# A change to a kernel

A Trainium2 kernel in raw Bass. Each change is traced through the code before it is run; then its result is given, and at the end why.

## The inputs

From the reference program:

~~~python
D_MODEL = 2048
BATCH = 1
SEQ = 256
DEPTH = 2
CHUNK = 64
N_MIXERS = 2
N_GDN_LAYERS = (DEPTH + 1) // 2
N_S5_LAYERS = DEPTH // 2
GDN_K_HEADS = 16
GDN_V_HEADS = 32
GDN_HEAD_K = 128
GDN_HEAD_V = 128
GDN_CONV = 4
GDN_KEY_DIM = GDN_K_HEADS * GDN_HEAD_K
GDN_VAL_DIM = GDN_V_HEADS * GDN_HEAD_V
GDN_CONV_DIM = 2 * GDN_KEY_DIM + GDN_VAL_DIM
GDN_PROJ_DIM = GDN_CONV_DIM + GDN_VAL_DIM + 2 * GDN_V_HEADS
S5_GROUP_CH = 16
S5_GROUPS = D_MODEL // S5_GROUP_CH
S5_STATE = 64
FF_DIM = 4 * D_MODEL
PLE_DIM = 256
NORM_EPS = 1e-6
L2_EPS = 1e-6
kernel_name = 'hybrid_gdn_s5_stream_encoder'
~~~

The reference program's inputs, by name, type and shape:

~~~text
x: float32 [1, 256, 2048]
p: float32 [2, 1, 256, 256]
norm_mix: float32 [2, 2048]
norm_mlp: float32 [2, 2048]
norm_ple: float32 [2, 2048]
norm_final: float32 [2048]
gdn_w_in: float32 [1, 2048, 12352]
gdn_conv_w: float32 [1, 4, 8192]
gdn_a_log: float32 [1, 32]
gdn_dt_bias: float32 [1, 32]
gdn_o_norm: float32 [1, 128]
gdn_w_out: float32 [1, 4096, 2048]
s5_w_in: float32 [1, 2048, 2048]
s5_lam_re: float32 [1, 128, 64]
s5_lam_im: float32 [1, 128, 64]
s5_log_step: float32 [1, 128]
s5_b_re: float32 [1, 128, 64, 16]
s5_b_im: float32 [1, 128, 64, 16]
s5_c_re: float32 [1, 128, 16, 64]
s5_c_im: float32 [1, 128, 16, 64]
s5_d: float32 [1, 2048]
s5_w_out: float32 [1, 2048, 4096]
mlp_w_up: float32 [2, 2048, 8192]
mlp_w_down: float32 [2, 8192, 2048]
ple_w_proj: float32 [2, 256, 2048]
ple_w_gate: float32 [2, 2048, 2048]
~~~

## The kernel

This version passes the check below. Parts that the changes do not touch are left out, as marked.

~~~python
import math
from contextlib import ExitStack
import concourse.bass as bass
from concourse import mybir
ALU = mybir.AluOpType
ACT = mybir.ActivationFunctionType
F32 = mybir.dt.float32
F32R = mybir.dt.float32r
def span(x, n):
    return slice(x, x + n) if isinstance(x, int) else bass.ds(x, n)
P = 128
NT = 256
D = 2048
KT = D // P
FF = 4 * D
KH = 16
QUARTERS = 4
QK = KT // QUARTERS
EPS = 1e-6
MAGIC = 12582912.0
C_ID, C_ONE, C_U, C_SAME, C_M16, C_L1, C_L2, C_HALF, C_T, C_PAR = 0, 128, 256, 384, 512, 640, 768, 896, 1152, 1408
C_EPS = 1414
V_MIX, V_MLP, V_PLE, V_FIN, V_D = 0, 32, 64, 96, 112
H_BETA, H_NGC, H_BHALF, H_BEXP, H_KD, H_COLS = 0, 4, 8, 12, 14, 16
GDN_CHUNKS = 6 * KH
LAM_PARAMS, N_PARAMS, SIDE_PARAMS = 4, 6, 10
UNITS = 32
TWO_PI_EXACT = 2 * math.pi
TWO_PI = 6.283185
PI_BELOW = 3.1415925
TP1, TP2 = 6.28125, 2029 / 2 ** 20
TP3 = 2 * math.pi - TP1 - TP2
class Sems:
    def __init__(self, nc, ctx):
        self._nc, self._ctx, self._made = nc, ctx, {}
    def __call__(self, name):
        if name not in self._made:
            self._made[name] = self._ctx.enter_context(self._nc.semaphore(name))
        return self._made[name]
def trunk(nc, t, out):
    with ExitStack() as ctx:
        S = Sems(nc, ctx)
        def sb(name, shape, dt=F32, scope=ctx):
            return scope.enter_context(nc.sbuf_tensor(name, shape, dt))
        bank = [ctx.enter_context(nc.psum_tensor(f"bank{i}", [P, 512], F32)) for i in range(8)]
# ... lines 46 to 89 left out
        def gs(name, shape, dt=F32):
            return sb(name, shape, dt, g1)
# ... lines 92 to 107 left out
        T = [gs(f"T{i}", [P, 4, P]) for i in range(4)]
# ... lines 109 to 117 left out
        def ls(name, shape, dt=F32):
            return sb(name, shape, dt, g2)
# ... lines 120 to 158 left out
        h_dram = nc.dram_tensor("h_scratch", (P, KT, NT), F32, kind="Internal").ap()
        gc_dram = nc.dram_tensor("gc_scratch", (2, KH, 2 * P), F32, kind="Internal").ap()
        b_dram = nc.dram_tensor("b_scratch", (UNITS, P, 512), F32, kind="Internal").ap()
        c_dram = nc.dram_tensor("c_scratch", (UNITS, P, 4, P), F32, kind="Internal").ap()
        r_dram = nc.dram_tensor("r_scratch", (UNITS, P, 2, P), F32, kind="Internal").ap()
        k_dram = nc.dram_tensor("k_scratch", (UNITS * 64, 224), F32, kind="Internal").ap()
        u_dram = nc.dram_tensor("u_scratch", (KT, P, NT), F32, kind="Internal").ap()
# ... lines 166 to 173 left out
        w_s5o_d = t["s5_w_out"][0].rearrange("(kt p) n -> p kt n", p=P)
        plan, n0, t0 = {}, GDN_CHUNKS, GDN_CHUNKS
        shapes = [("gout", 8, 4, 2)]
        for l in range(2):
# ... lines 178 to 182 left out
        for name, rounds, chunks, tiles in shapes:
            plan[name] = (n0, t0, rounds, chunks, tiles)
            n0 += rounds * chunks
            t0 += rounds * tiles
        N_CHUNKS = n0
        def landed_before(n):
            if n < GDN_CHUNKS:
                return n // 3 + 1
            m = n - GDN_CHUNKS
            return m // 4 + 1 + (GDN_CHUNKS // 3 if m % 4 < 3 else 0)
        def raw_slot(n):
            return n % 3 if n < GDN_CHUNKS else (n - GDN_CHUNKS) % 4
        def gc_rows(r):
            at = gc_dram[:, r, :] if isinstance(r, int) else gc_dram[:, span(r, 1), :].rearrange("b o q -> b (o q)")
            return at.unsqueeze(0).to_broadcast([P, 2, 2 * P])
        def load(sp, slot, src, split_done):
            if split_done is not None:
                sp.wait_ge(S("lo_ready"), split_done)
            sp.dma_start(raw[slot][:, :].rearrange("p (k n) -> p k n", k=KT), src).then_inc(S(f"raw_landed{slot}"), 16)
        def split_hi(eng, n, q, slot, landed, reused=True, par=None, later=0):
            if q == 0:
                eng.wait_ge(S(f"raw_landed{slot}"), 16 * landed)
            if reused:
                eng.wait_ge(S("weights_used"), 4 * n - 7 + q + later)
            c = slice(q * QK * P, (q + 1) * QK * P)
            eng.activation(w_hi[par][:, c], raw[slot][:, c], ACT.Copy).then_inc(S("hi_ready"), 1)
        def split_lo(eng, n, q, slot, par):
            eng.wait_ge(S("hi_ready"), 4 * n + q + 1)
            c = slice(q * QK * P, (q + 1) * QK * P)
            eng.tensor_tensor(w_lo[par][:, c], raw[slot][:, c], w_hi[par][:, c].bitcast(F32),
                              ALU.subtract).then_inc(S("lo_ready"), 1)
        def multiply(eng, n, q, par, tpar, rhs, k0=0, kend=KT, tile_free=None, last=False):
            if tile_free is not None:
                eng.wait_ge(S("acc_freed"), tile_free)
            eng.wait_ge(S("lo_ready"), 4 * n + q + 1)
            a = acc[tpar]
            for i in range(QK):
                kt = q * QK + i
                w = slice(kt * P, (kt + 1) * P)
                eng.matmul(a[:, :], w_hi[par][:, w], rhs[:, k0 + kt, :], start=(k0 + kt == 0), stop=False)
                mm = eng.matmul(a[:, 0:NT], w_lo[par][:, w], rhs[:, k0 + kt, 0:NT], start=False,
                                stop=(k0 + kt == kend - 1))
            mm.then_inc(S("weights_used"), 1)
        def half_copy(eng, n_end, tau, par, first=False, later=0):
            eng.wait_ge(S("weights_used"), 4 * n_end + later)
            if not first:
                eng.wait_ge(S("acc_freed"), tau - 1)
            eng.activation(half[:, par, :], acc[par][:, NT:2 * NT], ACT.Copy).then_inc(S("half_copied"), 1)
        def sum_halves(eng, tau, par, dst):
            eng.wait_ge(S("half_copied"), tau + 1)
            eng.tensor_tensor(dst, acc[par][:, 0:NT], half[:, par, :], ALU.add).then_inc(S("acc_freed"), 1)
        def norm_feed_scalar(eng, k, tile, gain, updated):
            eng.wait_ge(S("h_updated"), updated)
            first = isinstance(tile, int) and tile == 0
            eng.wait_ge(S("sq_summed"), tile + (KT * k + (2 if first else 1)))
            eng.activation(sqb[:, 0 if first else 1, :], h[:, span(tile, 1), :], ACT.Square).then_inc(S("squared"), 1)
            if gain is not None:
                norm_hi(eng, tile, gain)
        def norm_hi(eng, tile, gain):
            eng.activation(act[:, span(tile, 1), 0:NT], h[:, span(tile, 1), :], ACT.Copy,
                           scale=vec[:, span(tile + gain, 1)]).then_inc(S("norm_hi"), 1)
        def norm_lo(eng, k, tile, gain):
            eng.wait_ge(S("norm_hi"), tile + (KT * k + 1))
            eng.scalar_tensor_tensor(act[:, span(tile, 1), NT:2 * NT], h[:, span(tile, 1), :], vec[:, span(tile + gain, 1)],
                                     act[:, span(tile, 1), 0:NT].bitcast(F32), ALU.mult, ALU.subtract).then_inc(S("act_ready"), 1)
        def norm_add(eng, k, tile):
            if isinstance(tile, int) and tile == 0:
                return
            eng.wait_ge(S("squared"), tile + (KT * k + 1))
            eng.wait_ge(S("sq_summed"), tile + (KT * k + 1))
            eng.tensor_tensor(sqb[:, 0, :], sqb[:, 0, :], sqb[:, 1, :], ALU.add).then_inc(S("sq_summed"), 1)
        def norm_sum(eng, k):
            eng.wait_ge(S("sq_summed"), KT * (k + 1) + 1)
            eng.matmul(F[:, 0:NT], ones, sqb[:, 0, :], start=True, stop=True).then_inc(S("sq_summed"), 1)
        def norm_root(eng, k):
            eng.wait_ge(S("sq_summed"), 2 + KT * (k + 1))
            eng.activation(rms[:, :], F[:, 0:NT], ACT.Sqrt, scale=1.0 / D, bias=eps[:, 0:1]).then_inc(S("rms_root"), 1)
        def norm_scale(eng, k):
            eng.wait_ge(S("rms_root"), k + 1)
            eng.reciprocal(rms[:, :], rms[:, :]).then_inc(S("rms_ready"), 1)
            eng.wait_ge(S("rms_ready"), k + 1)
        def s5_rounds(eng, tile):
            for j in range(4):
                tile(0, j)
            with eng.Fori(1, 3) as i:
                for j in range(4):
                    tile(i, j)
            for j in range(4):
                tile(3, j)
        def ahead(i, j, d):
            return not isinstance(i, int) or 0 <= 4 * i + j + d < KT
        norm_of, h_done, upd = {}, {}, 0
# ... lines 275 to 282 left out
        K_FINAL, H_FINAL = k, upd
# ... lines 284 to 292 left out
        def idx(x, n=1):
            return slice(x, x + n) if isinstance(x, int) else bass.ds(x, n)
        def one_of(d, v):
            return d[v] if isinstance(v, int) else d[bass.ds(v, 1)][0]
        def s5_weights(eng, m):
            n0 = plan["s5in"][0]
            if m < KT:
                src = w_s5i_d[:, :, m * P:(m + 1) * P]
            else:
                j = m - KT
                src = w_s5o_d[:, :, (j % 2) * D + (j // 2) * P:(j % 2) * D + (j // 2 + 1) * P]
            load(eng, m % 4, src, 4 * (n0 + m) - 12)
        block = ctx.enter_context(nc.Block())
        @block.sync
        def _(sp):
# ... lines 308 to 328 left out
                col = 8192 + 256 * (KH - 1) + P * c
                load(sp, n % 3, w_in_d[:, :, col:col + P], 4 * (n - 2))
            def gout_src(i, j):
                return w_gout_d[j % 2][:, :, span(i * 256 + (j // 2) * P, P)] if not isinstance(i, int) else \
                    w_gout_d[j % 2][:, :, (2 * i + j // 2) * P:(2 * i + j // 2 + 1) * P]
            for j in range(4):
                n = GDN_CHUNKS + j
                if j == 3:
                    sp.wait_ge(S("mid_lo"), 1 + KH)
                    sp.wait_ge(S("h_saved"), 16)
                    sp.dma_start(h[:, :, :], h_dram).then_inc(S("h_loaded"), 16)
                load(sp, j, gout_src(0, j), 4 * (n - 2))
            def s5_parameters(v):
                if not isinstance(v, int) or v:
                    sp.wait_ge(S("spread"), v)
                for ri, nm in enumerate(("re", "im")):
                    sp.dma_start(b_in[:, ri, :, :], one_of(t[f"s5_b_{nm}"][0].rearrange(
                        "(c r g) p e -> c (g p) r e", g=2, r=2), v)).then_inc(S("bc_in"), 16)
                    sp.dma_start(c_in[0:64, ri, :], one_of(t[f"s5_c_{nm}"][0].rearrange(
                        "(c g) e p -> c (g e) p", g=4), v)).then_inc(S("bc_in"), 16)
                sp.dma_start(d_in[0:64, 0:1], one_of(t["s5_d"][0].rearrange("(c p o) -> c p o", p=64, o=1), v),
                             allow_slow_non_contiguous=True).then_inc(S("bc_in"), 16)
            def store_u(ct, j):
                sp.wait_ge(S("u_ready"), ct + 1)
                sp.dma_start(one_of(u_dram, ct), u[:, j % 2, :, :].rearrange("p t c -> p (t c)")).then_inc(S("u_saved"), 16)
            def load_uf(ct, j):
                if not isinstance(ct, int) or ct >= 4:
                    sp.wait_ge(S("y_done"), ct - 3)
                sp.wait_ge(S("u_saved"), ct * 16 + 16)
                src = one_of(u_dram, ct).rearrange("(a g) (t c) -> t g a c", g=32, t=4)
                for back in range(4):
                    sp.dma_start(uf[32 * back:32 * back + 32, j % 4, :, :], src[3 - back]).then_inc(S(f"u_in{j % 4}"), 16)
            def s5_tile(i, j):
                ct = i * 4 + j
                if ahead(i, j, 2):
                    store_u(ct + 2, j)
                    load_uf(ct + 2, j + 2)
            def sub_loads(name, i, j):
                n0 = plan[name][0]
                col = lambda step, off: span(i * step + off, P) if not isinstance(i, int) else slice(i * step + off, i * step + off + P)
                if name == "gout":
                    src = gout_src(i, j)
                elif name[:2] == "up":
                    src = w_up_d[int(name[2])][:, :, col(512, int(name[3]) * 4096 + j * P)]
                elif name[:4] == "down":
                    src = w_down_d[int(name[4])][2 * int(name[5]) + j % 2][:, :, col(256, (j // 2) * P)]
                elif name[:3] == "ple":
                    l = int(name[3])
                    src = w_gate_d[l][:, :, col(512, j * P)]
                elif name == "s5in":
                    src = w_s5i_d[:, :, col(512, j * P)]
                else:
                    src = w_s5o_d[:, :, col(256, (j % 2) * D + (j // 2) * P)]
                load(sp, j, src, i * 16 + (4 * (n0 + j) - (12 if name != "gout" else 8)))
                if name[:3] == "ple":
                    if l or not isinstance(i, int) or j >= 2:
                        sp.wait_ge(S("projected"), i * 4 + (16 * l + j - 1))
                    sp.dma_start(wp[:, j % 2, :, :], w_pp_d[l][:, :, col(512, j * P)]).then_inc(S(f"wp_in{j % 2}"), 16)
                if name in unit_of and j == 2:
                    s5_parameters(i + unit_of[name])
            for name, (n0, t0, rounds, chunks, tiles) in plan.items():
                first = 0
                if name == "ple0":
                    first = 1
                    for j in range(4):
                        sub_loads(name, 0, j)
                        if j == 1:
                            sp.wait_ge(S("C_ready"), UNITS)
                            sp.dma_start(pn[:, :, :], t["p"][0][0].rearrange("(b p) e -> p b e", p=P)).then_inc(S("p_in"), 16)
                if name == "s5in":
                    for j in range(4):
                        sub_loads(name, 0, j)
                    sp.wait_ge(S("b_saved"), 32 * UNITS)
                    sp.wait_ge(S("c_saved"), 16 * UNITS)
                    sp.wait_ge(S("k_saved"), 16 * UNITS)
                    for m in (4, 5):
                        s5_weights(sp, m)
                    for ct in range(2):
                        store_u(ct, ct)
                        load_uf(ct, ct)
                    s5_rounds(sp, s5_tile)
                    continue
                if name in ("gout", "s5out"):
                    first = 1
                with sp.Fori(first, rounds) as i:
                    for j in range(4):
                        sub_loads(name, i, j)
                if name == "s5out":
                    sp.wait_ge(S("s5_lo"), 1 + KT)
                    sp.dma_start(pn[:, :, :], t["p"][1][0].rearrange("(b p) e -> p b e", p=P)).then_inc(S("p_in"), 16)
            for i in range(8):
                sp.wait_ge(S("row_ready"), i + 1)
                sp.dma_start(out[0].rearrange("(b p) d -> b p d", p=P)[i % 2][:, (i // 2) * 512:(i // 2 + 1) * 512],
                             row_out[i]).then_inc(S(f"stored{i % 2}"), 16)
            for a in range(2):
                sp.wait_ge(S(f"stored{a}"), 64)
        @block.tensor
        def _(pe):
            for name in ("sq_summed", "sq_summed"):
                pe.sem_inc(S(name), 1)
            def turn_x(src, again):
                for g in range(8):
                    bk = (C, Dk, E, F)[g % 4]
                    if g >= 4:
                        pe.wait_ge(*((S("h0_ready"), g - 3) if again else (S("act_ready0"), 2 * (g - 4) + 2)))
                    for a in range(2):
                        for b in range(2):
                            mm = pe.transpose(bk[:, a * NT + b * P:a * NT + (b + 1) * P],
                                              src[:, b, (2 * g + a) * P:(2 * g + a + 1) * P], ident)
                    mm.then_inc(S("x_turned"), 1)
# ... lines 439 to 457 left out
            def ba_turn():
                pe.wait_ge(S("ba_out"), 2)
                for b in range(2):
                    for half_ in range(2):
                        mm = pe.matmul(A[:, b * 64:(b + 1) * 64], ba_out[:, half_ * NT + b * P:half_ * NT + (b + 1) * P],
                                       cf[:, 15, :], start=(half_ == 0), stop=(half_ == 1))
                mm.then_inc(S("ba_done"), 1)
            def squared_lengths(r):
                pe.wait_ge(S("sq_ready"), r + 1)
                pe.matmul(Dk[:, :], ones, sq[:, :, :].rearrange("p m q -> p (m q)"), start=True, stop=True).then_inc(S("ssum"), 1)
            def key_products(r):
                pe.wait_ge(S("qkn_ready"), r + 1)
                for b in range(2):
                    mm = pe.matmul(F[:, b * P:(b + 1) * P], kq[:, 1, b, :], kq[:, 1, b, :], start=True, stop=True)
                mm.then_inc(S("kk_done"), 1)
# ... lines 473 to 493 left out
            def four(bk, lhs, rhs, name, turn_=False):
                for m in range(4):
                    if turn_:
                        mm = pe.transpose(bk[:, m * P:(m + 1) * P], lhs[:, m, :], ident)
                    else:
                        mm = pe.matmul(bk[:, m * P:(m + 1) * P], lhs[:, m, :], rhs[:, m, :], start=True, stop=True)
                mm.then_inc(S(name), 1)
# ... lines 501 to 611 left out
            def head(r, last):
                for s in range(24):
                    if s < 8 or not last:
                        c, q = s // 4, s % 4
                        n = 6 * r + 4 + c
                        multiply(pe, n, q, c % 2, c % 2, act, tile_free=n - 1 if q == 0 else None)
                    if s == 16 and not last:
                        squared_lengths(r + 1)
                    core(r, s)
                    if s == 21 and not last:
                        key_products(r + 1)
# ... lines 623 to 625 left out
            def turn_p(l):
                pe.wait_ge(S("p_in"), 16 * (l + 1))
                for e in range(2):
                    for b in range(2):
                        mm = pe.transpose(E[:, e * NT + b * P:e * NT + (b + 1) * P], pn[:, b, e * P:(e + 1) * P], ident)
                mm.then_inc(S("p_turned"), 1)
            def turn_c(v):
                pe.wait_ge(S("c_spread"), v + 1)
                if not isinstance(v, int) or v:
                    pe.wait_ge(S("c_copied"), v)
                for e in range(2):
                    mm = pe.transpose(A[:, e * P:(e + 1) * P], c_blk[:, e, :, :].rearrange("p g q -> p (g q)"), ident)
                mm.then_inc(S("c_turned"), 1)
# ... lines 639 to 655 left out
            def state_inputs(ct, i, j):
                pe.wait_ge(S(f"u_in{j}"), i * 64 + 64)
                pe.wait_ge(S(f"b_in{j % 2}"), i * 32 + 16 * (j // 2 + 1))
                if ahead(i, j, -2):
                    pe.wait_ge(S("rotated_in"), ct - 1)
                for a in range(4):
                    for ri in range(2):
                        mm = pe.matmul((A, B)[j % 2][:, (2 * a + ri) * 64:(2 * a + ri + 1) * 64], m_b[:, j % 2, a, ri, :],
                                       uf[:, j, a, :], start=True, stop=True)
                mm.then_inc(S("v_done"), 1)
            def outputs(ct, i, j):
                pe.wait_ge(S(f"c_in{j % 2}"), i * 160 + 80 * (j // 2 + 1))
                pe.wait_ge(S("x_ready"), ct + 1)
                if not isinstance(ct, int) or ct >= 2:
                    pe.wait_ge(S("z_ready"), ct - 1)
                for a in range(4):
                    dst = (C, Dk)[j % 2][:, a * 64:(a + 1) * 64]
                    later = (C, Dk)[j % 2][:, a * 64 + 1:(a + 1) * 64]
                    pe.matmul(dst, m_t[:, j % 2, a, :], uf[:, j, a, :], start=True, stop=False)
                    pe.matmul(later, m_c[:, j % 2, a, 0, :], x[:, j % 2, 0, a, 0:63], start=False, stop=False)
                    mm = pe.matmul(later, m_c[:, j % 2, a, 1, :], x[:, j % 2, 1, a, 0:63], start=False, stop=True)
                mm.then_inc(S("y_done"), 1)
            def by_channel(ct, j):
                pe.wait_ge(S("z_ready"), ct + 1)
                if not isinstance(ct, int) or ct >= 2:
                    pe.wait_ge(S("s5_lo"), ct)
                for t_ in range(4):
                    for a in range(4):
                        mm = pe.matmul((E, F)[j % 2][32 * a:32 * a + 32, t_ * 64:(t_ + 1) * 64], ident[:, 32 * t_:32 * t_ + 32],
                                       z5[:, j % 2, a * 64:(a + 1) * 64], start=True, stop=True)
                mm.then_inc(S("z_turned"), 1)
            def back_one(i, j):
                return (i, j - 1) if j else (i - 1, 3)
            def s5_out_early(c, q):
                n0, t0 = plan["s5out"][0:2]
                pe.wait_ge(S("s5_lo"), 1 + QK * (q + 1))
                multiply(pe, n0 + c, q, c, c, mid, tile_free=t0 + c - 1 if q == 0 else None)
            def s5_in_tile(i, j):
                n0, t0 = plan["s5in"][0:2]
                ct = i * 4 + j
                state_inputs(ct, i, j)
                for q in range(QUARTERS):
                    if ahead(i, j, 3):
                        multiply(pe, ct + (n0 + 3), q, (j + 1) % 2, (j + 1) % 2, act, tile_free=ct + (t0 + 2) if q == 0 else None)
                    elif q < 2:
                        s5_out_early(*((0, 0), (0, 1), (1, 0), (1, 1), (0, 2), (1, 2))[2 * (j - 1) + q])
                    if q == 0 and ahead(i, j, -1):
                        outputs(ct - 1, *back_one(i, j))
                    if q == 1 and ahead(i, j, -2):
                        by_channel(ct - 2, j)
            for name, (n0, t0, rounds, chunks, tiles) in plan.items():
                if name[:3] == "ple":
                    if name == "ple1":
                        turn_p(1)
                        pe.wait_ge(S("pT_ready"), 2)
                if name == "s5in":
                    for q in range(QUARTERS):
                        pe.wait_ge(S("act_ready"), 1 + KT * norm_of[name] + QK * (q + 1))
                        multiply(pe, n0, q, 0, 0, act, tile_free=t0 - 1 if q == 0 else None)
                        if q == 1:
                            norm_sum(pe, norm_of[name])
                    for c in (1, 2):
                        for q in range(QUARTERS):
                            multiply(pe, n0 + c, q, c % 2, c % 2, act, tile_free=t0 + c - 1 if q == 0 else None)
                    s5_rounds(pe, s5_in_tile)
                    outputs(KT - 1, 3, 3)
                    for ct in (KT - 2, KT - 1):
# ... lines 723 to 726 left out
                def product_round(i):
                    for j in range(2 if name == "s5out" and isinstance(i, int) else 0, 4):
                        n = i * 4 + (n0 + j)
                        two = tiles == 2
                        tj = j // 2 if two else j
                        tau = i * tiles + (t0 + tj)
                        for q in range(QUARTERS):
                            if name in norm_of and j == 0 and isinstance(i, int):
# ... lines 735 to 739 left out
                            multiply(pe, n, q, j % 2, tj % 2, act if tiles == 4 and name != "s5out" else mid,
                                     k0=KT * (j % 2) if two else 0, kend=2 * KT if two else KT,
                                     tile_free=tau - 1 if q == 0 and (not two or j % 2 == 0) else None)
                            if q == 1 and name in norm_of and j == 0 and isinstance(i, int):
                                norm_sum(pe, norm_of[name])
# ... lines 745 to 777 left out
        def _(se):
# ... lines 779 to 781 left out
            def link(ins):
                link_n[0] += 1
                ins.then_inc(S("scalar_setup"), 1)
                se.wait_ge(S("scalar_setup"), link_n[0])
                return ins
            def A_(dst, src, f=ACT.Copy, **kw):
                return se.activation(dst, src, f, **kw)
# ... lines 789 to 851 left out
            A_(ga[:, 11, :], ga[:, 11, :], ACT.Exp).then_inc(S("setup_functions"), 1)
            def gate_tanh(n, par, src, ready, v_ready, first=False):
                se.wait_ge(S(ready), v_ready)
                if not first:
                    se.wait_ge(S("gated"), n - 1)
                A_(tanh[:, par, :], src, ACT.Tanh, scale=0.5).then_inc(S("tanh_ready"), 1)
            fl = lambda a: a[:, :, :].rearrange("p m q -> p (m q)")
            def squares(r, gated):
                se.wait_ge(S("gated"), gated)
                A_(fl(sq), y[:, 0:2, :].rearrange("p a n -> p (a n)"), ACT.Square).then_inc(S("sq_ready"), 1)
            def inverse_lengths(r, o_too):
                se.wait_ge(S("ssum"), r + 1)
                A_(fl(rn), Dk[:, :], ACT.Ln, scale=0.25, bias=eps[:, 0:1]).then_inc(S("lengths_read"), 1)
                if o_too:
                    o_lengths(r - 1)
                se.wait_ge(S("lengths_read"), r + 1)
                A_(fl(rn), fl(rn), ACT.Exp, scale=-0.5).then_inc(S("qk_inverse"), 1)
                if o_too:
                    o_inverse(r - 1)
            def o_lengths(r):
                se.wait_ge(S("osum_done"), r + 1)
                A_(fl(orn), E[:, :], ACT.Ln, scale=1.0 / (128 * 128), bias=eps[:, 0:1]).then_inc(S("o_log"), 1)
            def o_inverse(r):
                se.wait_ge(S("o_log"), r + 2)
                A_(fl(orn), fl(orn), ACT.Exp, scale=-0.5).then_inc(S("o_inverse"), 1)
# ... lines 877 to 1026 left out
            def splits(i, name, j):
                n0, t0, rounds, chunks, tiles = plan[name]
                s = (j + 1) % 4
                n = i * 4 + (n0 + j + 1)
                first_out = name == "s5out" and isinstance(i, int)
                if first_out and j == 0:
                    return
                for q in range(QUARTERS):
                    split_hi(se, n, q, s, i + landed_before(n0 + j + 1), par=(j + 1) % 2,
                             later=q if first_out and j == 1 and q >= 2 else 0)
            def tile_post(name, i, j, tj):
# ... lines 1038 to 1047 left out
                elif name == "s5out" and j % 2:
                    se.wait_ge(S("acc_freed"), tau + 1)
                    A_(tanh[:, 1, :], summed[:, 1, :], ACT.Tanh, scale=0.5).then_inc(S("glu_tanh"), 1)
                if name in feeds and (name != "s5out" or j % 2):
# ... lines 1052 to 1054 left out
            def unit_out(v):
# ... lines 1056 to 1063 left out
                se.wait_ge(S("C_ready"), v + 1)
                se.dma_start(one_of(c_dram, v), c_pow[:, :, :, 32:160].rearrange("p a r q -> p (a r) q")).then_inc(S("c_saved"), 16)
                se.wait_ge(S("b_copied"), v + 1)
                se.dma_start(one_of(b_dram, v), b_out[:, :]).then_inc(S("b_saved"), 16)
            def kernel_out(v):
                se.wait_ge(S("K_ready"), v + 1)
                se.dma_start(k_dram[idx(v * 64, 64)], k_out[0:64, :]).then_inc(S("k_saved"), 16)
            def c_turned_out(v):
                se.wait_ge(S("c_turned"), v + 1)
                if not isinstance(v, int) or v:
                    se.wait_ge(S("c_saved"), v * 16)
                A_(c_pow[:, :, :, 0:32].rearrange("p a r q -> p r a q"),
                   A[:, 0:NT].rearrange("p (r q) -> p r q", r=2)[:, :, 0:64].rearrange("p r (a q) -> p r a q", a=2)
                   ).then_inc(S("c_copied"), 1)
            def rotations(v):
                se.wait_ge(S("turns_ready"), v + 1)
                if not isinstance(v, int) or v:
                    se.wait_ge(S("b_saved"), v * 32)
                fl2 = lambda a: a.rearrange("p a n -> p (a n)")
                A_(fl2(r_out[:, 0, :, :]), fl2(chunk_turns[:, :, :]), ACT.Abs).then_inc(S("turn_sized"), 1)
                A_(fl2(r_out[:, 1, :, :]), fl2(chunk_turns[:, :, :]), ACT.Sin, scale=TWO_PI)
                se.wait_ge(S("turn_sized"), v + 1)
                A_(fl2(r_out[:, 0, :, :]), fl2(r_out[:, 0, :, :]), ACT.Sin, scale=-TWO_PI,
                   bias=tcol[:, 5:6]).then_inc(S("rot_made"), 1)
                se.wait_ge(S("rot_made"), v + 1)
                se.dma_start(one_of(r_dram, v), r_out[:, :, :, :].rearrange("p s a n -> p s (a n)")).then_inc(S("b_saved"), 16)
            def s5_unit(i, name, j):
                v = i + unit_of[name]
                if j == 0 and (not isinstance(v, int) or v):
                    unit_out(v - 1)
                if j == 1:
                    c_turned_out(v)
                if j == 2:
                    rotations(v)
                    if not isinstance(v, int) or v:
                        kernel_out(v - 1)
            def gelu(step, ct, j):
                if step == 0:
                    se.wait_ge(S("y_done"), ct + 1)
                    if not isinstance(ct, int) or ct:
                        se.wait_ge(S("z_ready"), ct)
                    A_(gl[:, 0, :], (C, Dk)[j % 2][:, 0:NT], ACT.Square, scale=math.sqrt(0.044715)).then_inc(S("gelu_sq"), 1)
                elif step == 1:
                    se.wait_ge(S("gelu_arg"), ct + 1)
                    A_(gl[:, 0, :], gl[:, 1, :], ACT.Tanh, scale=math.sqrt(2 / math.pi)).then_inc(S("gelu_tanh"), 1)
            def s5_hi(ct, i, j):
                se.wait_ge(S("z_turned"), ct + 1)
                A_(mid[:, idx(ct), 0:NT].rearrange("p o (c t) -> p (o c) t", t=4), (E, F)[j % 2][:, 0:NT].rearrange("p (t c) -> p c t", t=4),
                   scale=0.5).then_inc(S("s5_hi"), 1)
            def back(i, j, d):
                return (i, j - d) if j >= d else (i - 1, j - d + 4)
            def s5_tile(i, j):
                n0, t0 = plan["s5in"][0:2]
                ct = i * 4 + j
                if ahead(i, j, 2):
                    half_copy(se, ct + (n0 + 3), ct + (t0 + 2), j % 2)
                if ct + 6 < KT + 4:
                    s5_weights(se, ct + 6)
                for q in range(QUARTERS):
                    if ahead(i, j, 2):
                        split_hi(se, ct + (n0 + 4), q, j, i + landed_before(n0 + j + 4), par=j % 2)
                    if q == 2 and ahead(i, j, -1):
                        gelu(0, ct - 1, (j + 3) % 4)
                if ahead(i, j, -1):
                    gelu(1, ct - 1, (j + 3) % 4)
                if ahead(i, j, -2):
                    s5_hi(ct - 2, *back(i, j, 2))
# ... lines 1131 to 1187 left out
        def _(gp):
# ... lines 1189 to 1214 left out
            TT = gp.tensor_tensor
            done = [0]
            def step(ins, v=0, first=0):
                ins.then_inc(S("pool_step"), 1)
                done[0] += 1
                gp.wait_ge(S("pool_step"), v * UNIT_STEPS + first + done[0])
            UNIT_STEPS = 16
# ... lines 1222 to 1250 left out
            BASE = done[0]
# ... lines 1252 to 1323 left out
            def kernel_diagonal(v):
                gp.wait_ge(S("k_copied"), v + 1)
                TT(k_out[0:64, 96:128], k_out[0:64, 96:128], d_blk[0:64, :], ALU.add).then_inc(S("K_ready"), 1)
                gp.wait_ge(S("K_ready"), v + 1)
# ... lines 1328 to 1331 left out
            def load_b(ct, i, j):
                gp.dma_start(m_b[:, j % 2, :, :, :].rearrange("p (h a) r q -> p h (a r q)", h=2),
                             b_dram[idx(ct * 2, 2)].rearrange("h p x -> p h x")).then_inc(S(f"b_in{j % 2}"), 16)
            def load_r(ct, j):
                for h in range(2):
                    gp.dma_start(m_r[:, j % 2, :, 2 * h:2 * h + 2, :].rearrange("p s a n -> p s (a n)"),
                                 one_of(r_dram, ct * 2 + h)).then_inc(S(f"r_in{j % 2}"), 16)
            def load_c(ct, j):
                gp.dma_start(m_c[:, j % 2, :, :, :].rearrange("p (h a) r q -> p h (a r q)", h=2),
                             c_dram[idx(ct * 2, 2)].rearrange("h p x q -> p h (x q)")).then_inc(S(f"c_in{j % 2}"), 16)
                rows_ = k_dram[idx(ct * P, P)].rearrange("(a g) k -> g a k", g=32)
                for back in range(4):
                    gp.dma_start(m_t[32 * back:32 * back + 32, j % 2, :, :],
                                 rows_[:, :, 32 * back:32 * back + P]).then_inc(S(f"c_in{j % 2}"), 16)
# ... lines 1346 to 1353 left out
            gp.wait_ge(S("h_updated"), 1 + h_done["s5in"])
            def s5_tile(i, j):
                ct = i * 4 + j
                a = j % 2
                if ahead(i, j, -1):
                    gp.wait_ge(S("x_ready"), ct)
                gp.wait_ge(S("scanned"), ct + 1)
                gp.tensor_tensor(x_sin[:, :, :, :], st[:, :, :, :], m_r[:, a, 1, :, :].unsqueeze(2).to_broadcast([P, 4, 2, 64]),
                                 ALU.mult).then_inc(S("st_read"), 1)
                gp.wait_ge(S("st_read"), ct + 1)
                gp.wait_ge(S("x_turned_by_cos"), ct + 1)
                if ahead(i, j, -1):
                    gp.wait_ge(S("y_done"), ct)
                gp.tensor_tensor(x[:, a, 0, :, :], x_cos[:, :, 0, :], x_sin[:, :, 1, :], ALU.subtract)
                gp.tensor_tensor(x[:, a, 1, :, :], x_cos[:, :, 1, :], x_sin[:, :, 0, :], ALU.add).then_inc(S("x_ready"), 1)
                if ahead(i, j, 2):
                    load_b(ct + 2, i, j)
                    load_r(ct + 2, j)
                if ahead(i, j, 1):
                    load_c(ct + 1, j + 1)
            s5_rounds(gp, s5_tile)
        @block.vector
        def _(ve):
# ... lines 1377 to 1379 left out
            def link(ins):
                link_n[0] += 1
                ins.then_inc(S("vector_setup"), 1)
                ve.wait_ge(S("vector_setup"), link_n[0])
            TT, TS, STT = ve.tensor_tensor, ve.tensor_scalar, ve.scalar_tensor_tensor
# ... lines 1385 to 1494 left out
            link(TS(onorm[:, :], onorm[:, :], 0.5 * 128 ** -0.5, None, ALU.mult))
            def gate(n, par, dst):
                ve.wait_ge(S("tanh_ready"), n + 1)
                STT(dst, tanh[:, par, :], 1.0, dst, ALU.add, ALU.mult).then_inc(S("gated"), 1)
            def take(n, j):
                sum_halves(ve, n, n % 2, pre[:, j, 3:NT + 3])
            def conv(hd, n, j):
                fi = 4 * hd + j
                tile = (hd, hd + 16, 2 * hd + 32, 2 * hd + 33)[j]
                at = span(tile, 1) if not isinstance(tile, int) else slice(tile, tile + 1)
                ve.tensor_copy(conv_f[:, j, :].unsqueeze(2), conv_w[:, :, at]).then_inc(S("taps_ready"), 1)
                ve.wait_ge(S("acc_freed"), n + 1)
                ve.wait_ge(S("taps_ready"), fi + 1)
                TS(y[:, j, :], pre[:, j, 0:NT], conv_f[:, j, 0:1], None, ALU.mult).then_inc(S("tap_added"), 1)
                for k in range(1, 4):
                    ve.wait_ge(S("tap_added"), 3 * fi + k)
                    ins = STT(y[:, j, :], pre[:, j, k:k + NT], conv_f[:, j, k:k + 1], y[:, j, :], ALU.mult, ALU.add)
                    ins.then_inc(S("tap_added" if k < 3 else "conv_done"), 1)
            def gate(n, par, dst):
                ve.wait_ge(S("tanh_ready"), n + 1)
                STT(dst, tanh[:, par, :], 1.0, dst, ALU.add, ALU.mult).then_inc(S("gated"), 1)
            fl = lambda a: a[:, :, :].rearrange("p m q -> p (m q)")
            def scalars(r):
                at = span(r, 1) if not isinstance(r, int) else slice(r, r + 1)
                ve.tensor_copy(hs[:, :].unsqueeze(1), gt[:, at, :]).then_inc(S("hs_ready"), 1)
            def unit_qk(r):
                ve.wait_ge(S("qk_inverse"), r + 1)
                STT(fl(qkn), y[:, 0:2, :].rearrange("p a n -> p (a n)"), 0.5, fl(rn), ALU.mult,
                    ALU.mult).then_inc(S("qkn_ready"), 1)
            def key_matrix(r):
                ve.wait_ge(S("kk_done"), r + 1)
                ve.wait_ge(S("dec_ready"), r + 1)
                ve.wait_ge(S("hs_ready"), r + 1)
                for m in range(4):
                    b = m // 2
                    last = STT(Mp[:, m, :], F[:, b * P:(b + 1) * P], hs[:, H_BETA + m:H_BETA + m + 1], dec[:, m, :],
                               ALU.mult, ALU.mult)
                last.then_inc(S("M_ready"), 1)
                ve.wait_ge(S("M_ready"), r + 1)
                TT(Pm[:, :, :], Mp[:, :, :], M16N.unsqueeze(1).to_broadcast([P, 4, P]), ALU.mult).then_inc(S("P_ready"), 1)
# ... lines 1535 to 1642 left out
            def head(r, last):
                for s in range(24):
                    if s < 8 or not last:
                        m = 5 + s // 4
                        split_lo(ve, 6 * r + m, s % 4, 0 if last and m == 6 else m % 3, m % 2)
                    if s == 19 and not last:
                        unit_qk(r + 1)
                    core(r, s)
                    around(r, s, last)
            with ve.Fori(0, KH - 1) as r:
                head(r, False)
            head(KH - 1, True)
            def times_rms(tau, a, count):
                ve.wait_ge(S("acc_freed"), tau + 1)
                TT(summed[:, a, :], summed[:, a, :], rms[:, :], ALU.mult).then_inc(S("scaled"), 1)
                ve.wait_ge(S("scaled"), count)
            def tile_post(name, i, j, tj):
                n0, t0, rounds, chunks, tiles = plan[name]
                tau = i * tiles + (t0 + tj)
                a = tj % 2
                if name[:2] == "up":
                    tile = 32 * (2 * int(name[2]) + int(name[3])) + j + 1
                    sum_halves(ve, tau, a, summed[:, a, :])
                    times_rms(tau, a, i * 4 + (scaled_before[name] + j + 1))
                    ve.wait_ge(S("hidden_lo"), i * 4 + max(tile - 1, 1))
                    STT(normed[:, a, :], summed[:, a, :], 0.0, summed[:, a, :], ALU.max, ALU.mult).then_inc(S("hidden"), 1)
# ... lines 1669 to 1671 left out
                elif name[:3] == "ple":
                    sum_halves(ve, tau, a, summed[:, a, :])
                    times_rms(tau, a, i * 4 + (scaled_before[name] + j + 1))
                    ct = i * 4 + (16 * int(name[3]) + j)
                    ve.wait_ge(S("projected"), ct + 1)
# ... lines 1677 to 1682 left out
                elif name == "s5out":
                    if not a:
                        ve.wait_ge(S("glu_ready"), 1 + i * 2 + j // 2)
                    sum_halves(ve, tau, a, summed[:, a, :])
                    if a:
                        pair = i * 2 + j // 2
# ... lines 1689 to 1694 left out
                else:
                    ve.wait_ge(S("h_updated"), 1 + i * 2 + (h_done[name] + tj))
                    sum_halves(ve, tau, a, summed[:, a, :])
                    ve.wait_ge(S("acc_freed"), tau + 1)
                    hv = h[:, span(i * 2 + tj, 1), :]
                    TT(hv, hv, summed[:, a, :], ALU.add).then_inc(S("h_updated"), 1)
                if name in feeds and feeds[name][1] is not None and (name != "s5out" or j % 2):
                    norm_lo(ve, feeds[name][0], i * 2 + j // 2, feeds[name][1])
                    norm_add(ve, feeds[name][0], i * 2 + j // 2)
                if name[:3] == "ple" and not (isinstance(i, int) and i * 4 + j < 2):
                    norm_add(ve, feeds[name][0], i * 4 + (j - 1))
            def gelu(step, ct, j):
                if step == 0:
                    ve.wait_ge(S("gelu_sq"), ct + 1)
                    STT(gl[:, 1, :], gl[:, 0, :], 1.0, (C, Dk)[j % 2][:, 0:NT], ALU.add, ALU.mult).then_inc(S("gelu_arg"), 1)
                else:
                    ve.wait_ge(S("gelu_tanh"), ct + 1)
                    if not isinstance(ct, int) or ct >= 2:
                        ve.wait_ge(S("z_turned"), ct - 1)
                    STT(z5[:, j % 2, :], gl[:, 0, :], 1.0, (C, Dk)[j % 2][:, 0:NT], ALU.add, ALU.mult).then_inc(S("z_ready"), 1)
            def s5_lo(ct, j):
                ve.wait_ge(S("s5_hi"), ct + 1)
                tok = lambda a: a.rearrange("p o (c t) -> p (o c) t", t=4)
                STT(tok(mid[:, idx(ct), NT:2 * NT]), (E, F)[j % 2][:, 0:NT].rearrange("p (t c) -> p c t", t=4), 0.5, tok(mid[:, idx(ct), 0:NT]).bitcast(F32), ALU.mult,
                    ALU.subtract).then_inc(S("s5_lo"), 1)
            def input_ready(ct, tau, par):
                sum_halves(ve, tau, par, summed[:, par, :])
                ve.wait_ge(S("acc_freed"), tau + 1)
                if not isinstance(ct, int) or ct >= 2:
                    ve.wait_ge(S("u_saved"), ct * 16 - 16)
                by_turn = lambda a: a.rearrange("p (c t) -> p t c", t=4)
                TT(u[:, par, :, :], by_turn(summed[:, par, :]), by_turn(rms[:, :]), ALU.mult).then_inc(S("u_ready"), 1)
            def s5_tile(i, j):
                n0, t0 = plan["s5in"][0:2]
                ct = i * 4 + j
                a = j % 2
                split = lambda q: split_lo(ve, ct + (n0 + 4), q, j, j % 2) if ahead(i, j, 2) else None
                cos, sin = (m_r[:, a, k, :, :].unsqueeze(2).to_broadcast([P, 4, 2, 64]) for k in range(2))
                if ahead(i, j, 2):
                    input_ready(ct + 2, ct + (t0 + 2), j % 2)
                split(0)
                ve.wait_ge(S("v_done"), ct + 1)
                ve.wait_ge(S(f"r_in{a}"), i * 64 + 32 * (j // 2 + 1))
                V = (A, B)[a][:, :].rearrange("p (a r c) -> p a r c", a=4, r=2)
                TT(in_cos[:, :, :, :], V, cos, ALU.mult)
                TT(in_sin[:, :, :, :], V, sin, ALU.mult).then_inc(S("rotated_in"), 1)
                split(1)
                ve.wait_ge(S("rotated_in"), ct + 1)
                if ahead(i, j, -1):
                    ve.wait_ge(S("st_read"), ct)
                TT(st[:, :, 0, :], in_cos[:, :, 0, :], in_sin[:, :, 1, :], ALU.add)
                TT(st[:, :, 1, :], in_cos[:, :, 1, :], in_sin[:, :, 0, :], ALU.subtract).then_inc(S("st_ready"), 1)
                split(2)
                ve.wait_ge(S("st_ready"), ct + 1)
                for pr in range(4):
                    decay = s5v[:, 0, idx(ct * 4 + pr)].to_broadcast([P, 64])
                    for e in range(2):
                        last = ve.tensor_tensor_scan(st[:, pr, e, :], decay, st[:, pr, e, :], 0.0, ALU.mult, ALU.add)
                last.then_inc(S("scanned"), 1)
                split(3)
                ve.wait_ge(S("scanned"), ct + 1)
                if ahead(i, j, -1):
                    ve.wait_ge(S("x_ready"), ct)
                TT(x_cos[:, :, :, :], st[:, :, :, :], cos, ALU.mult).then_inc(S("x_turned_by_cos"), 1)
                if ahead(i, j, -1):
                    gelu(0, ct - 1, (j + 3) % 4)
                    gelu(1, ct - 1, (j + 3) % 4)
                if ahead(i, j, -2):
                    s5_lo(ct - 2, (j + 2) % 4)
            def splits(i, name, j):
                n0 = plan[name][0]
                if name == "s5out" and isinstance(i, int) and j == 0:
                    return
                for q in range(QUARTERS):
                    split_lo(ve, i * 4 + (n0 + j + 1), q, (j + 1) % 4, (j + 1) % 2)
            for name, (n0, t0, rounds, chunks, tiles) in plan.items():
                last_phase = name == list(plan)[-1]
                if name == "gout":
                    ve.wait_ge(S("h_loaded"), 16)
                elif h_done[name]:
                    ve.wait_ge(S("h_updated"), 1 + h_done[name])
                if name == "s5in":
                    norm_add(ve, norm_of[name], KT - 1)
                    with ve.Fori(0, KT // 2) as i:
                        for a in range(2):
                            norm_lo(ve, norm_of[name], i * 2 + a, gain_of[name])
                    norm_scale(ve, norm_of[name])
                    for c in (1, 2, 3):
                        for q in range(QUARTERS):
                            split_lo(ve, n0 + c, q, c, c % 2)
                        if c < 3:
                            input_ready(c - 1, t0 + c - 1, c - 1)
                    s5_rounds(ve, s5_tile)
                    for step in range(2):
                        gelu(step, KT - 1, 3)
                    for j in (2, 3):
                        s5_lo(12 + j, j)
                    continue
                def product_round(i):
                    for j in range(4):
                        splits(i, name, j)
                        if name in norm_of and j == 0 and isinstance(i, int):
                            norm_scale(ve, norm_of[name])
                        if tiles == 4 or j % 2:
                            tile_post(name, i, j, j if tiles == 4 else j // 2)
                product_round(0)
                with ve.Fori(1, rounds - 1 if last_phase else rounds) as i:
                    product_round(i)
                if last_phase:
                    for j in range(4):
                        if j < 3:
                            splits(rounds - 1, name, j)
                        if tiles == 4 or j % 2:
                            tile_post(name, rounds - 1, j, j if tiles == 4 else j // 2)
            norm_add(ve, K_FINAL, KT - 1)
            ve.wait_ge(S("h_updated"), 1 + H_FINAL)
# ... lines 1811 to 1814 left out
_INS = ["x", "p", "norm_mix", "norm_mlp", "norm_ple", "norm_final", "gdn_w_in", "gdn_conv_w", "gdn_a_log",
# ... lines 1816 to 1830 left out
def kernel(**inputs):
# ... lines 1832 to 1837 left out
    for name in _INS + ["constants"]:
        a = _constants() if name == "constants" else _np.ascontiguousarray(inputs[name])
        arrays[f"in_{name}_dram"] = a
        tensors[name] = nc.dram_tensor(f"in_{name}_dram", a.shape, _mybir.dt.from_np(a.dtype), kind="ExternalInput").ap()
    out = nc.dram_tensor("out_0_dram", (1, NT, D), _mybir.dt.float32, kind="ExternalOutput").ap()
# ... lines 1843 to 1846 left out
~~~

## The check

Each version is built for the chip and then run in the instruction-level simulator with its race detector on. The run must end, and the outputs must be finite and agree with the reference within bounds. A version can fail by a data race, a semaphore race, a deadlock, NaN or inf, wrong values, a read of memory that it has not written, or a refusal by the build. The simulator fills memory that was never written with NaN and refuses most reads of bytes that still belong to an earlier tile.

## Change 1, to the kernel above

~~~diff
--- before.py
+++ after.py
@@ -362,7 +362,8 @@
                 ct = i * 4 + j
                 if ahead(i, j, 2):
                     store_u(ct + 2, j)
-                    load_uf(ct + 2, j + 2)
+                if ahead(i, j, -1) and ahead(i, j, 1):
+                    load_uf(ct + 1, j + 1)
             def sub_loads(name, i, j):
                 n0 = plan[name][0]
                 col = lambda step, off: span(i * step + off, P) if not isinstance(i, int) else slice(i * step + off, i * step + off + P)
~~~

### Trace

1. The diff, hunk by hunk.
 - Only hunk, in the SP queue's `s5_tile`: `load_uf(ct + 2, j + 2)` is removed from under `if ahead(i, j, 2):`, leaving `store_u(ct + 2, j)` there.
 - The same hunk adds `if ahead(i, j, -1) and ahead(i, j, 1): load_uf(ct + 1, j + 1)`. Touched: DRAM `u_dram`, SBUF `u` and `uf`, semaphores `u_ready`, `u_saved`, `y_done`, `u_in0` to `u_in3`.

2. Is each tile still loaded once, into the right slot? The prologue does `store_u(ct, ct)` and `load_uf(ct, ct)` for ct 0 and 1. At ct=0, `ahead(0,0,-1)` is false, so nothing loads. At ct=1, tile 2 goes to slot 2; at ct=3, tile 4 goes to slot 4%4=0. Inside the Fori, `ahead` returns True, so i=1, j=0 loads tile 5 into slot 1. At ct=14, tile 15 goes to slot 3; at ct=15, `ahead(3,3,1)` is 16<16, false. Tiles 0 to 15 appear once each, and PE's `S(f"u_in{j}"), i * 64 + 64` still matches four DMAs per tile.

3. Can a load overwrite a `uf` slot in use? Tile 4 replaces tile 0 in slot 0 after `sp.wait_ge(S("y_done"), ct - 3)`, that is y_done >= 1. `outputs(0)` raises it on its last matmul, after `state_inputs(0)` on the same PE queue, whose matmuls complete in program order. That closes slot reuse.

4. Does the later load deadlock? SP at ct=1 first waits u_ready >= 4 for `store_u(3)`. Vector's `input_ready(3)` at its tile 1 needs `half_copied` from Scalar's tile 1, which needs chunk n0+3, multiplied in PE's tile 0. That tile needs uf tile 0 only. `input_ready(3)` also waits u_saved >= 3*16-16 = 32, supplied by stores 0 and 1. Vector tile 0 and Pool tile 0 consume v_done 1 and x_ready 1, not uf tile 2. There is no cycle at the start; at ct=14 SP has no store left and only waits for stores already issued.

5. Which stores can be in flight when `u_saved` is waited on? Before the change, each `store_u(n)` was followed directly by `load_uf(n)`, whose `sp.wait_ge(S("u_saved"), ct * 16 + 16)` held SP until store n landed, so one store was in flight at a time. The new order is:
 - prologue: store 0, wait 16, store 1, wait 32;
 - ct=0: store 2 is issued, with no u_saved wait after it;
 - ct=1: wait u_ready >= 4, issue store 3, then `load_uf(2)` waits u_saved >= 48.

6. Does anything force store 2 to land before store 3 is issued? `u_ready` 4 comes from `input_ready(3)`, which asks only u_saved >= 32 (step 4), meaning stores 0 and 1. SP itself waits only on u_ready. Stores 2 and 3 can therefore be outstanding together, both doing `.then_inc(S("u_saved"), 16)`.

7. What does 48 then mean? The count starts at 32, and the missing 16 can be a mixture of increments of stores 2 and 3. The Trainium skill's page "DMA: Bandwidth & Descriptors" says a transfer's increments arrive separately from its engines, that completion is not FIFO per issuing engine, and that two in-flight DMAs sharing a semaphore let a threshold pass before the earlier one has landed. Both being on SP's queue does not close this. The wait for 48 can be met by different increments, and `load_uf(2)` would then read `u_dram` tile 2 while store 2 still writes it.

8. Is this limited to one trip? At ct=5 (i=1, j=1), store 7 is issued and `load_uf(6)` waits 6*16+16 = 112 while stores 6 and 7 may both be outstanding. Only `load_uf(15)` at ct=14 waits for the total 256. Correcting the scope: Vector is affected as well. `input_ready(4)` waits u_saved >= 48 before overwriting `u` parity 0, which store 2 reads; store 3 may contribute to that count too.

9. Are other lines in doubt? Shapes, slices and the issuing engine of the moved DMAs are unchanged, and no buffer is added. The left-out parts named (`core`, `around` and the rest) are not needed: the two issuing lines and every printed u_saved wait are visible.

10. Forecast. Coverage, slot reuse and progress close. The ambiguous count on u_saved is present in the order itself, first at the wait for 48. The possible stale read of `u_dram` and early overwrite of `u` are consequences of that ambiguous wait, so the semaphore race ranks first.

Verdict before the run: it fails with a semaphore race (chance of passing: 6 in 100).

### Result

The version failed with a semaphore race.

~~~text
SemaphoreRace: SP (I-525) waits for semaphore $126 u_saved >= 48, which can be met by SP (I-521) (incremented it to 48) and also by SP (I-523) (incremented it to 64): on hardware the wait may pass after either.
~~~

## Trying a fix

Step 7 found this fault. I-521 is store 2, I-523 is store 3, and I-525 is the `u_saved` >= 48 wait of `load_uf(2)`. A wait inside `store_u` before each later store also covers the wait in `input_ready` that step 8 names.

~~~diff
--- before.py
+++ after.py
@@ -351,4 +351,6 @@
             def store_u(ct, j):
                 sp.wait_ge(S("u_ready"), ct + 1)
+                if not isinstance(ct, int) or ct:
+                    sp.wait_ge(S("u_saved"), ct * 16)
                 sp.dma_start(one_of(u_dram, ct), u[:, j % 2, :, :].rearrange("p t c -> p (t c)")).then_inc(S("u_saved"), 16)
             def load_uf(ct, j):
~~~

Store n now starts only after 16 * n, the total of stores 0 to n - 1. Its increments are thus ordered after those counted by `load_uf(n - 1)` and by `input_ready(n + 1)`. The new wait needs only stores already issued, so it adds no cycle, and the loads keep their later place. The remaining risk is a second fault that the build or detector had not reached, possibly in a left-out part. Chance of passing: 91 in 100.

The patched version passed the check.

The run confirms that the added wait clears the reported race and that no second fault shows; the patched version was not run on a chip. It cures the fault: store n starts only once stores 0 to n - 1 have landed, and the later loads stay. It gives up any overlap of two `u` stores. A semaphore for each half of `u`, with the counts in `load_uf` and `input_ready` adapted, is another place to mend.

## Why change 1 failed

The deciding rule comes from the Trainium skill's "DMA: Bandwidth & Descriptors": two DMAs in flight on one semaphore can fill a threshold before the earlier one lands. Before the change, the `u_saved` wait in `load_uf(n)` stood between `store_u(n)` and `store_u(n + 1)` and protected both waiters. By the page a chip could be harmed too: `load_uf(2)` could read stale `u_dram` (not run).

The trace in hindsight. Step 4 is wrong in two details: Pool's tile 0 raises `x_ready` 1 and does not consume it, and at ct=14 `load_uf(15)` also waits for `y_done` >= 12. Steps 5 to 7 decided it and hold. The recount agrees: 32 before store 2, 112 for `load_uf(6)`, 256 for `load_uf(15)`. The result settles the ambiguous wait on SP. The message does not name step 8's Vector wait for 48 in `input_ready(4)`. It follows from the same count, and in the patched version it is covered because store 3 is issued only after SP has seen 48. Stale data and early overwrite were not observed in a run.

To carry over. When a change moves a DMA's completion wait behind the issue of a later DMA that increments the same semaphore, check that the threshold cannot be reached with the later one's increments, or that each in-flight slot has its own semaphore.
